# A change to a kernel

A Trainium2 kernel in raw Bass. Each change is traced through the code before it is run; then its result is given, and at the end why.

## The inputs

From the reference program:

~~~python
D_MODEL = 1024
BATCH = 1
SEQ = 256
DEPTH = 4
N_MIXERS = 3
GRID_W = 64
D_FF = 2816
NORM_EPS = 1e-6
HG_HEADS = 8
HG_DK = D_MODEL // HG_HEADS
HG_DV = D_MODEL // HG_HEADS
HG_CHUNK = 16
NA_HEADS = 16
NA_HEAD_DIM = D_MODEL // NA_HEADS
NA_WIN_R = 8
NA_WIN_C = 16
MLA_HEADS = 16
MLA_Q_LORA = 768
MLA_KV_LORA = 256
MLA_NOPE = 64
MLA_ROPE = 32
MLA_V = 64
ROPE_THETA = 10000.0
Q_BLOCK = 128
N_A = (DEPTH + 2) // 3
N_B = (DEPTH + 1) // 3
N_C = DEPTH // 3
NEG_INF = -1e30
DEPTH_2 = 2
HEAD_DIM = 64
CONV_CH = 256
CONV_K = 31
SC_CH = 256
SC_K = 3
SWA_Q_HEADS = 4
SWA_KV_HEADS = 2
WINDOW = 128
BLOCK = 128
FOX_HEADS = 4
N_BUCKETS = 32
MAX_DISTANCE = 128
N_BRANCH = 4
EPS = 1e-6
NEG_INF_2 = -1e30
SWA_COLS = (SWA_Q_HEADS + 2 * SWA_KV_HEADS) * HEAD_DIM
FOX_COLS = 3 * FOX_HEADS * HEAD_DIM + FOX_HEADS
SPLITS = tuple(int(s) for s in np.cumsum(_SIZES)[:-1])
IN_COLS = int(sum(_SIZES))
_drawn_inputs = setup_inputs
def setup_inputs(seed=0):
    out = dict(first_inputs(seed))
    for name, value in second_inputs(seed + 1).items():
        if name != "x":
            out[name + "_2"] = value
    return out
def setup_inputs(seed=0):
    import zlib
    import numpy as np
    out = dict(_drawn_inputs(seed))
    spreads = {}
    factors = {'na_q_norm': 8.0,
     'na_k_norm': 8.0,
     'mla_q_a_norm': 8.0,
     'mla_kv_a_norm': 8.0,
     'mla_q_norm': 8.0,
     'mla_k_norm': 8.0,
     'conf_dw_b_2': 4.549,
     'conf_ln_g_2': 45.752,
     'conf_ln_b_2': 113.125,
     'swa_q_norm_2': 50.442,
     'swa_k_norm_2': 56.626,
     'swa_sink_2': 200.0,
     'fox_q_norm_2': 54.164,
     'fox_k_norm_2': 58.955,
     'ffn2_norm_2': 12.257,
     'rel_bias_2': 49.096,
     'ffn1_norm_2': 8.0,
     'b_forget_2': 28.056,
     'mix_norm_2': 2.68}
    for name, (base, spread) in spreads.items():
        noise = np.random.default_rng([zlib.crc32(name.encode()), seed]).standard_normal(out[name].shape)
        drawn = base * np.exp(spread * noise) if base else spread * noise
        out[name] = __import__('jax').numpy.asarray(drawn.astype(out[name].dtype))
    for name, factor in factors.items():
        out[name] = (out[name] * factor).astype(out[name].dtype)
    return out
~~~

## The kernel

This version passes the check below. Parts that the changes do not touch are left out, as marked.

~~~python
from contextlib import ExitStack
import numpy as np
import concourse.bass as bass
from concourse import mybir
F32 = mybir.dt.float32
F32R = mybir.dt.float32r
BF16 = mybir.dt.bfloat16
U8 = mybir.dt.uint8
ACT = mybir.ActivationFunctionType
ALU = mybir.AluOpType
AX_X = mybir.AxisListType.X
P = 128
T = 256
# ... lines 14 to 21 left out
LOW = 3
# ... lines 23 to 25 left out
SLAB = TILES * P
NEG = -1e30
HG_HEADS = 8
HG_LAYERS = (0, 3)
HALVES = (1, 2, 4, 8, 16, 32, 64)
GROUP = HG_HEADS // 2
TREE_STEPS = ([("own", 0)] + [(n, 0) for n in range(7)] + [("own", 1), ("across", 0)] + [(n, 1) for n in range(6)]
# ... lines 33 to 36 left out
NA_HEADS = 16
NA_DIM = 64
# ... lines 39 to 41 left out
MLA_HEADS = 16
MLA_Q = 768
MLA_KV = 256
NOPE = 64
ROPE = 32
# ... lines 47 to 56 left out
MIXERS = ["hg", "na", "mla", "hg", "branches", "branches"]
def plan():
    at, out = 0, []
    for kind in MIXERS:
# ... lines 61 to 63 left out
        at = ffn2 + FFN_SLABS
# ... lines 65 to 67 left out
PARAMS = {}
def _params():
    at = 0
# ... lines 71 to 82 left out
N_PARAMS = _params()
CONSTS = {}
# ... lines 85 to 91 stand in the diff
        at += width
    return at
N_CONSTS = _consts()
# ... lines 95 to 98 left out
    def up(self, sem, n=1):
        self[sem] = self.get(sem, 0) + n
        return self[sem]
    def now(self, sem):
        return self.get(sem, 0)
def build(nc, W, PRM, CST, START, RPB, XIN, OUT, TOE_ROWS, TOE):
    ctx = ExitStack()
    with ctx:
        def sb(name, shape, dt=F32):
            return ctx.enter_context(nc.sbuf_tensor(name, shape, dt))
        def sem(name):
            return ctx.enter_context(nc.semaphore(name))
# ... lines 111 to 115 left out
        cst = sb("cst", [P, N_CONSTS])
# ... lines 117 to 119 left out
        gs = sb("gs", [P, 2, T])
        sg = sb("sg", [P, 2, T])
        ends = sb("ends", [P, 2 * KC, T], F32R)
# ... lines 123 to 125 left out
        rstd = sb("rstd", [P, T])
        rstdT = sb("rstdT", [P, TT])
# ... lines 128 to 133 stand in the diff
        oml = sb("oml", [P, 2, HG_HEADS])
        noml = sb("noml", [P, 2, HG_HEADS])
        lbt = sb("lbt", [P, 6 * HG_HEADS])
        zero16 = sb("zero16", [1, 4 * P], BF16)
        small = sb("small", [P, 8, 8])
        work = sb("work", [P, 10 * KC * T])
        acc = [ctx.enter_context(nc.psum_tensor(f"acc{i}", [P, 2, T], F32)) for i in range(4)]
        wide = ctx.enter_context(nc.psum_tensor("wide", [P, 4, 2, T], F32))
# ... lines 142 to 173 left out
        evac = sem("evac")
# ... lines 175 to 178 left out
        root_ready = sem("root_ready")
        spread_done = sem("spread_done")
# ... lines 181 to 183 left out
        guess_ready = sem("guess_ready")
# ... lines 185 to 211 left out
        def par(name, i=0, n=1, p=P):
            a, _ = PARAMS[name]
            return prm[0:p, a + i:a + i + n]
        def con(name, i=0, n=None, p=P):
            a, w = CONSTS[name]
            return cst[0:p, a + i:a + i + (w if n is None else n)]
        ident = con("ident")
        ones = con("ones")
        def region(at, n=1):
# ... lines 221 to 225 left out
        def backwards(ap):
            dims = [list(d) for d in ap.ap]
            step, n = dims[-1]
# ... lines 229 to 235 left out
        def halves(ap):
            return ap.rearrange("p a (b t) -> p (a b) t", b=2)
        def half64(h):
            return slice(64 * (h % 2), 64 * (h % 2) + 64)
# ... lines 240 to 249 left out
        hg_o, hg_sq = act3(0), act3(3)
# ... lines 251 to 255 left out
        squares_at = {"na": [bits(8, 2), bits(8, 3)], "branches": [bits(3, 0), bits(3, 1)]}
# ... lines 257 to 262 left out
        ml_krr, ml_sqr, ml_krot = act3(4)[:, 0, :], act3(4)[:, 1:5, :], act3(4)[:, 5, :]
        ml_rkv, ml_rq = act3(4)[:, 6, :], act3(4)[:, 7, :]
        ml_sqk, ml_qg = act3(0)[:, 0, :], act3(1)[:, 0:4, :]
        ml_v = region(6).rearrange("p (a n) -> p a n", a=TT)
        ml_sqn = act3(7)
# ... lines 268 to 287 left out
        def _(sp):
            half = SLAB // 2
# ... lines 290 to 305 left out
            sp.dma_start(raw[:, 0, 0:half], W[0][:, 0:half]).then_inc(first_half, 16)
            sp.dma_start(raw[:, 0, half:SLAB], W[0][:, half:SLAB]).then_inc(slab_loaded[0], 16)
            sp.dma_start(raw[:, 1, :], W[1]).then_inc(slab_loaded[1], 16)
            sp.dma_start(cst[:, :], CST).then_inc(consts_loaded, 16)
# ... lines 310 to 332 left out
        def _(pe):
# ... lines 334 to 347 left out
            def bank():
                n = n_prod[0]
                n_prod[0] += 1
                if n >= 2:
                    pe.wait_ge(evac, n - 1)
                return prod[n % 2]
# ... lines 354 to 392 left out
            def project(s, rhs=operand, **kw):
                slab_in(s)
                chunks(bank(), s, rhs, **kw).then_inc(slab_done, 1)
# ... lines 396 to 491 left out
            def attention(kind, heads, scores, values):
# ... lines 493 to 496 left out
                def step(i, between=None):
# ... lines 498 to 532 left out
            def hg(s):
# ... lines 534 to 537 left out
                def sums(name):
                    n = TREE_STEP[name]
                    if n >= 2:
                        kind, g = TREE_STEPS[n - 2]
                        if (kind, g) in COPIES:
                            pe.wait_ge(copied, b_copied + COPIES[kind, g])
                        elif kind == "out":
                            pe.wait_ge(mix_taken, b_out + g + 1)
                        else:
                            pe.wait_ge(tree_taken, b_taken + 7 * g + kind + 1)
# ... lines 548 to 552 left out
                def own_tokens(g):
                    pe.wait_ge(tree_ready, b_grown + GROWN["own", g])
# ... lines 555 to 559 left out
                def level(n, g):
                    half = HALVES[n]
# ... lines 562 to 592 left out
                def output_sums(g):
                    b = stat_bank()
# ... lines 595 to 610 stand in the diff
                    project(s + 6 + n)
                    level(n, 0)
                token_columns()
                out = [bank() for _ in range(TT)]
# ... lines 615 to 631 left out
                q0 = output_sums(0)
# ... lines 633 to 635 left out
                q1 = output_sums(1)
                output_spread(q0)
                output_spread(q1)
# ... lines 639 to 643 left out
                for j in range(1, 4):
                    project(s + 20 + j, mixed)
# ... lines 646 to 666 stand in the diff
                q, b = n_stat[0] % 2, stat_bank()
                for j in range(2, 5):
# ... lines 669 to 686 left out
                step = attention("na", NA_HEADS,
# ... lines 688 to 692 left out
                step(0)
                step(1)
                value_part(out, s + 11, 1)
                for i in range(2, NA_HEADS // 2 + 3):
                    step(i)
                pe.wait_ge(ot_ready, ot_base + NA_HEADS // 2)
# ... lines 699 to 707 stand in the diff
                c.up(mix_ready, 9 + 2)
                c.up(norm_ready, 1 + 4 + 2 + 2)
                def up(s):
                    project(s, mixed, k_chunks=6)
                def keys_and_values(s):
                    slab_in(s)
                    for u in range(2):
                        chunks(bank(), s, lambda k: mixed(6 + k), k_chunks=2, first=8 * u).then_inc(mid_done, 1)
# ... lines 716 to 721 left out
                def rotate(mixed_by_now, sources):
                    pe.wait_ge(mix_ready, mixes + mixed_by_now)
                    b = bank()
                    for i, src in enumerate(sources):
                        last = nc.tensor.matmul(b[:, i, :], con("rot"), src, start=True, stop=True)
                    last.then_inc(rot_done, 1)
# ... lines 728 to 748 stand in the diff
                project(s + 2)
                pe.wait_ge(sq_ready, c.up(sq_ready))
                stats([(ones, ml_sq[:, 6 + i, :]) for i in range(2)])
# ... lines 752 to 754 left out
                stats([(ones, ml_sq[:, i, :]) for i in range(MLA_Q // P)])
# ... lines 756 to 765 left out
                qk = key_sums()
                up(s + 8)
                q0, b = n_stat[0] % 2, stat_bank()
                query_sums(0, b, 0)
# ... lines 770 to 776 stand in the diff
                    pe.wait_ge(norm_ready, norms + 1 + g + 1)
                    spread_ropes(qk, g, [(i, acc[g][:, i, :]) for i in range(2)])
# ... lines 779 to 781 left out
                q1, b = n_stat[0] % 2, stat_bank()
                query_sums(1, b, 0)
                rotate(11, [ml_qg[:, 2 + i, :] for i in range(2)])
                pe.wait_ge(root_ready, c.up(root_ready))
                ropes = bank()
# ... lines 787 to 793 stand in the diff
                pe.wait_ge(evac, roped)
                step = attention("mla", MLA_HEADS,
                                 lambda h, tt: [(ml_qn[half64(h), h // 2, tt * P:(tt + 1) * P], ml_kn[half64(h), h // 2, :]),
                                                (ml_qr[part32(h), h // 4, tt * P:(tt + 1) * P], ml_kr[part32(h), h // 4, :])],
                                 lambda h, kt: ml_v[:, kt, h * 64:(h + 1) * 64])
                def second_half():
                    pe.wait_ge(root_ready, c.up(root_ready))
                    b = bank()
# ... lines 802 to 808 stand in the diff
                step(1)
                step(2)
                pe.wait_ge(var_ready, n_stat[0])
                step(3, second_half)
                for i in range(4, MLA_HEADS // 2 + 3):
                    step(i)
# ... lines 815 to 933 left out
        def _(act):
# ... lines 935 to 941 left out
            def root(width, rows=P):
                tables("natural_log_exp_and_others")
                q = n_stat[0] % 2
                n_stat[0] += 1
                act.wait_ge(var_ready, c.up(var_ready))
                nc.scalar.activation(guess[0:rows, q, 0:width], var[0:rows, q, 0:width], ACT.Ln).then_inc(act_step, 1)
                act.wait_ge(act_step, c.up(act_step))
                nc.scalar.activation(guess[0:rows, q, 0:width], guess[0:rows, q, 0:width], ACT.Exp, scale=-0.5).then_inc(guess_ready, 1)
# ... lines 950 to 967 left out
            def complete(gain, signal, s=None):
                for j in range(4):
                    act.wait_ge(signal, c.up(signal))
# ... lines 971 to 1016 left out
            def attention(heads, kind):
# ... lines 1018 to 1020 left out
                def step(i):
# ... lines 1022 to 1037 left out
            def hg(s, which, gain):
# ... lines 1039 to 1101 left out
                    ahead(s + 13 + n)
                    sigmoid(sg[:, :, :], gs[:, :, :])
# ... lines 1104 to 1112 stand in the diff
                complete(gain, evac, s + 20)
            def head_square(kind, j, src, taken=None):
# ... lines 1115 to 1117 left out
                square(squares_at[kind][j % 2], src)
            def na(s, gain):
                root(T)
                base = c.now(sq_taken)
                taken = {2: base + 1, 3: base + 2, 4: base + 3, 6: base + 4, 7: base + 5}
                for j in range(8):
# ... lines 1124 to 1134 stand in the diff
                step = attention(NA_HEADS, "na")
                step(0)
                step(1)
                ahead(s + 11)
                for i in range(2, NA_HEADS // 2 + 3):
                    step(i)
                complete(gain, evac, s + 12)
            def mla(s, gain):
# ... lines 1143 to 1164 left out
                evacuated_square(ml_sqk, ml_krr)
                for j in range(2):
                    for u in range(2):
                        m = 2 * j + u
                        evacuated_square(ml_sqn[:, 2 * m:2 * m + 2, :], ml_kn[:, 2 * m:2 * m + 2, :])
                        c.up(evac)
                    ahead(s + 5 + j)
                    if j == 0:
# ... lines 1173 to 1179 stand in the diff
                evacuated_square(ml_sqn[:, 2:4, :], ml_qn[:, 2:4, :])
# ... lines 1181 to 1187 stand in the diff
                evacuated_square(ml_sqn[:, 6:8, :], ml_qn[:, 6:8, :])
                ahead(s + 12)
# ... lines 1190 to 1196 stand in the diff
            def branches(s, gain, l):
                act.wait_ge(toe_kept, 16)
                act.dma_start(toe, TOE).then_inc(toe_loaded, 16)
                root(T)
                base = c.now(sq_taken)
                for j in range(4):
                    src = (br_q[:, 0:2, :], br_k[:, 0:2, :], br_q[:, 2:4, :], br_k[:, 2:4, :])[j]
                    ahead(s + j)
# ... lines 1205 to 1211 stand in the diff
                act.wait_ge(act_step, c.up(act_step))
                nc.scalar.activation(br_l, br_l, ACT.Ln, bias=con("ones", 0, 1, FOX_HEADS)).then_inc(log_ready, 1)
# ... lines 1214 to 1232 left out
                def turned(i):
                    for u in range(2):
                        act.wait_ge(t_done, c.up(t_done))
                        nc.scalar.activation(probsT[u], acc[2 * (i % 2) + u][:, :, :], ACT.Copy).then_inc(pt_ready, 1)
# ... lines 1237 to 1304 left out
            half = SLAB // 2
            act.wait_ge(first_half, 16)
            nc.scalar.activation(high[:, 0, 0:half], raw[:, 0, 0:half], ACT.Copy).then_inc(first_high, 1)
            act.wait_ge(slab_loaded[0], 16)
            nc.scalar.activation(high[:, 0, half:SLAB], raw[:, 0, half:SLAB], ACT.Copy).then_inc(high_ready, 1)
# ... lines 1310 to 1328 left out
        def _(dve):
# ... lines 1330 to 1333 left out
            def link(ins):
                ins.then_inc(vec_step, 1)
                dve.wait_ge(vec_step, c.up(vec_step))
            def own(ins, signal):
                ins.then_inc(signal, 1)
                dve.wait_ge(signal, c.up(signal))
# ... lines 1340 to 1347 left out
            def low_of(s, i=None):
                dve.wait_ge(high_ready, s + 1 if i is None else i * TURN + (s + 1))
                v.tensor_tensor(low[:, s % LOW, :], raw[:, s % RAW, :], high[:, s % HIGH, :].bitcast(F32),
                                ALU.subtract).then_inc(low_ready, 1)
            def lows(s, n=1):
                for j in range(s + LOW, s + n + LOW):
                    if j < SLABS + SPARE:
                        dve.wait_ge(slab_done, j + 1 - LOW)
                        low_of(j)
            def half_low(s, part, signal):
                if s >= LOW:
                    dve.wait_ge(slab_done, s + 1 - LOW)
                cols = slice(part * SLAB // 2, (part + 1) * SLAB // 2)
                v.tensor_tensor(low[:, s % LOW, cols], raw[:, s % RAW, cols], high[:, s % HIGH, cols].bitcast(F32),
                                ALU.subtract).then_inc(signal, 1)
            def variance(width, n, factor=1.0, rows=P):
                q = n_stat[0] % 2
                n_stat[0] += 1
                dve.wait_ge(stat_done, c.up(stat_done))
                v.tensor_scalar(var[0:rows, q, 0:width], stat[q][0:rows, :, :].rearrange("p a t -> p (a t)")[:, 0:width],
                                factor / n, factor * EPS, ALU.mult, ALU.add).then_inc(var_ready, 1)
                c.up(var_ready)
                return q
            def inverse_root(q, width, out=None, signal=None, rows=P):
                dve.wait_ge(guess_ready, c.up(guess_ready))
                y, w, t = guess[0:rows, q, 0:width], var[0:rows, q, 0:width], newt[0:rows, 0:width]
                out = y if out is None else out
                link(v.scalar_tensor_tensor(t, y, -0.5, y, ALU.mult, ALU.mult))
# ... lines 1376 to 1381 stand in the diff
                                       ALU.mult, ALU.subtract).then_inc(xg_ready, 1)
            def split(src, at, n, signal, out=None):
                h, rest = out or (xh, xl)
                link(v.tensor_copy(h[:, at:at + n, :], src))
                own(v.tensor_tensor(rest[:, at:at + n, :], src, h[:, at:at + n, :].bitcast(F32), ALU.subtract), signal)
            def low_part(chunk, gain):
                dve.wait_ge(xh_ready, c.up(xh_ready))
                v.scalar_tensor_tensor(xl[:, chunk, :], x[:, chunk, :], par(gain, chunk), xh[:, chunk, :].bitcast(F32),
                                       ALU.mult, ALU.subtract).then_inc(xg_ready, 1)
            def token_norm(s, low_early=False):
# ... lines 1392 to 1397 left out
                v.tensor_tensor(sqsum, x_squares[:, 0, :], x_squares[:, 1, :], ALU.add).then_inc(sum_ready, 1)
                if not low_early:
                    half_low(s + 1, 1, low_ready)
                if s == 0:
                    dve.wait_ge(toe_row, 1)
                    v.tensor_copy(toe_rows, acc[0][0:SWA_HEADS, :, :].rearrange("p a t -> p (a t)")).then_inc(toe_rows_done, 1)
                q = variance(T, D)
                dve.wait_ge(high_ready, s + 3)
                if s + 2 >= LOW:
                    dve.wait_ge(slab_done, s + 3 - LOW)
# ... lines 1408 to 1425 left out
            def residual(s, gain):
                for j in range(4):
                    b = product(s + j)
                    pair = x[:, 2 * j:2 * j + 2, :]
                    v.tensor_tensor(pair, pair, b[:, :, :], ALU.add).then_inc(evac, 1)
# ... lines 1431 to 1438 left out
            def ffn(s0, gain, low_early, between=None):
# ... lines 1440 to 1463 left out
                with dve.Fori(0, (FI - 1) // 2) as i:
                    for u in range(2):
# ... lines 1466 to 1470 left out
                        v.tensor_tensor(gs[:, :, :], gates[:, :, 0, :], gs[:, :, :], ALU.add).then_inc(vec_step, 1)
# ... lines 1472 to 1476 left out
                        scale_by_token()
# ... lines 1478 to 1483 stand in the diff
                        dve.wait_ge(vec_step, i * 10 + (t0 + 5 * u + 4))
# ... lines 1485 to 1491 stand in the diff
                c.up(rest_copied, 2 * (FI - 1))
                n_prod[0] += 2 * (FI - 1)
                for j in range(4):
# ... lines 1495 to 1499 left out
                    ins = v.scalar_tensor_tensor(pair, acc[j][:, :, :], 0.5, pair, ALU.mult, ALU.add)
# ... lines 1501 to 1510 left out
            def attention(heads, kind, scale=None, bias=None):
                probs, _ = buffers[kind]
                pairs = heads // 2
                def largest(h):
                    st, b = small[:, h % 4, :], acc[h % 4][:, :, :]
                    dve.wait_ge(s_done, c.up(s_done))
                    if bias is not None:
                        added = bias(h)
                        k = added.shape[-1]
                        rows = b.rearrange("p a (r k) -> p (a r) k", k=k)
# ... lines 1521 to 1529 left out
                def step(i):
# ... lines 1531 to 1541 left out
            def head_norms(outs):
                for j, (out, gain) in enumerate(outs):
                    dve.wait_ge(spread_done, c.up(spread_done))
                    v.scalar_tensor_tensor(out, out, par(gain), acc[j][:, :, :], ALU.mult, ALU.mult).then_inc(norm_ready, 1)
                    c.up(norm_ready)
            def hg(s, which, gain):
# ... lines 1548 to 1570 left out
                def grow(n, g):
                    half = HALVES[n]
# ... lines 1573 to 1595 left out
                    if n == 0:
                        dve.wait_ge(copied, b_copied + COPIES["own", g])
# ... lines 1598 to 1610 left out
                def gated_outputs(g):
                    n = TREE_STEP["out", g]
                    dve.wait_ge(vec_step, c.now(vec_step))
                    for i in range(2):
                        b = 2 * g + i
                        dve.wait_ge(sq_ready, c.up(sq_ready))
                        last = v.scalar_tensor_tensor(hg_o[:, 2 * b:2 * b + 2, :], acc[2 * (n % 2) + i][:, :, :],
# ... lines 1618 to 1624 stand in the diff
                        pair = slice(2 * b, 2 * b + 2)
                        dve.wait_ge(spread_done, c.up(spread_done))
                        y = prod[n_prod[0] % 2]
                        n_prod[0] += 1
                        own(v.tensor_tensor(hg_o[:, pair, :], hg_o[:, pair, :], y[:, :, :], ALU.mult), evac)
                        link(v.tensor_copy(oh[:, pair, :], hg_o[:, pair, :]))
# ... lines 1631 to 1671 left out
            def na(s, gain):
                token_norm(s)
                def pair(out, m):
                    return out[:, 2 * m:2 * m + 2, :]
# ... lines 1676 to 1693 stand in the diff
                dve.wait_ge(bias_masked, NA_HEADS)
                step = attention(NA_HEADS, "na", NA_DIM ** -0.5, lambda h: backwards(na_b[:, h].rearrange("p a r k -> p (a r) k")))
                step(0)
                step(1)
                values(s + 11, na_v, 2 * T, 2 * T)
                lows(s + 10)
                step(2)
# ... lines 1701 to 1704 left out
            def mla(s, gain):
# ... lines 1706 to 1726 left out
                def normed(out, gain, bank, signal=norm_ready):
                    dve.wait_ge(spread_done, c.up(spread_done))
                    if gain is None:
                        ins = v.tensor_tensor(out, out, bank[:, :, :], ALU.mult)
                    else:
                        ins = v.scalar_tensor_tensor(out, out, par(gain), bank[:, :, :], ALU.mult, ALU.mult)
                    ins.then_inc(signal, 1)
# ... lines 1734 to 1759 left out
                for j in range(2):
# ... lines 1761 to 1764 left out
                    if j == 0:
                        rotation(ml_kr[:, 0:1, :], act3(4)[:, 5:6, :], 1)
                        inverse_root(latent_root, T, ml_rq)
                    lows(s + 5 + j)
# ... lines 1769 to 1777 stand in the diff
                for m in range(4):
                    normed(pair(ml_kn, m), "mla_kn", acc[m])
                evacuated(pair(ml_qn, 1), product(s + 9), ml_rq)
                lows(s + 9)
                for g in range(2):
# ... lines 1783 to 1792 stand in the diff
                dve.wait_ge(sq_ready, c.up(sq_ready, 3))
                rotation(pair(ml_qg, 1), pair(ml_qr, 1), 2)
# ... lines 1795 to 1797 left out
                for m in range(2):
                    normed(pair(ml_qn, m), "mla_qn", acc[2 + m])
# ... lines 1800 to 1810 stand in the diff
                    n_prod[0] += 1
                    normed(*((pair(ml_qr, 1), None, b) if j == 0 else (pair(ml_qn, 1 + j), "mla_qn", b)), signal=evac)
                for i in range(3, MLA_HEADS // 2 + 4):
                    step(i)
                residual(s + 13, gain)
            def branches(s, l, gain):
# ... lines 1817 to 1822 left out
                for j in range(5):
                    if j < 4:
                        scaled(pairs[j][0], product(s + j)[:, :, :])
                    else:
# ... lines 1827 to 1835 stand in the diff
                link(v.tensor_scalar(br_x, br_x, par(f"bf{l}", 0, 1, FOX_HEADS), None, ALU.add))
                link(v.tensor_scalar(br_ncum, br_x, -1.0, None, ALU.mult))
                own(v.tensor_tensor(br_cum, br_x, br_ncum, ALU.max), aux_ready)
                dve.wait_ge(log_ready, c.up(log_ready))
                link(v.scalar_tensor_tensor(br_x, br_x, 0.0, br_l, ALU.min, ALU.subtract))
                link(v.tensor_tensor_scan(br_l, con("ones", 0, 1, FOX_HEADS).to_broadcast([FOX_HEADS, T]), br_x, 0.0, ALU.mult, ALU.add))
# ... lines 1842 to 1844 left out
                probs, _ = buffers["branches"]
# ... lines 1846 to 2015 left out
            half_low(0, 1, low_ready)
# ... lines 2017 to 2022 stand in the diff
                link(v.tensor_tensor(rest, lbt[:, n:2 * n], lbt[:, 2 * n:3 * n], ALU.add))
                link(v.tensor_tensor(rest, rest, lbt[:, 3 * n:4 * n], ALU.add))
                link(v.tensor_tensor(whole, rest, lbt[:, 0:n], ALU.add))
                link(v.reciprocal(whole, whole))
                link(v.tensor_tensor(lbs[:, 1, :], rest, whole, ALU.mult))
                link(v.memset(lbs[:, 0, :], 0.0))
                link(v.tensor_scalar(oml[:, :, :], lbs[:, :, :], -1.0, 1.0, ALU.mult, ALU.add))
                link(v.tensor_scalar(noml[:, :, :], lbs[:, :, :], -1.0, None, ALU.add))
# ... lines 2031 to 2046 left out
        def _(pool):
            pool.wait_ge(start_loaded, 16)
            pool.wait_ge(toe_loaded, 16 * TT)
            for tt in range(TT):
                nc.gpsimd.tensor_tensor(toe[:, tt, :, :], toe[:, tt, :, :],
                                        over(start_const[:, SWMASK + tt * T:SWMASK + (tt + 1) * T], SWA_HEADS),
                                        ALU.add).then_inc(toe_masked, 1)
            pool.wait_ge(consts_loaded, 16)
            pool.wait_ge(bias_loaded, 16 * 16)
            for h in range(NA_HEADS):
                b = na_b[:, h].rearrange("p a r k -> p (a r) k")
                nc.gpsimd.tensor_tensor(b, b, over(con("namask"), 4 * TT), ALU.add).then_inc(bias_masked, 1)
            steps = 0
            for l in range(LAYERS_2):
                s = STAGES[LAYERS_1 + l][1]
                pool.wait_ge(low_ready, s + 8 + LOW + 1)
                out = br_conv[:, 1, :]
                nc.gpsimd.tensor_scalar(out, br_u[:, 1, 0:T], par(f"dw{l}", CONV_K), par(f"dwb{l}", 1), ALU.mult, ALU.add).then_inc(pool_step, 1)
                steps += 1
                for k in range(1, CONV_K):
# ... lines 2067 to 2069 left out
                    ins = nc.gpsimd.tensor_tensor(out, out, br_tap, ALU.add)
# ... lines 2071 to 2076 left out
                for br in (1, 2):
                    pool.wait_ge(low_ready, s + 24 + br + LOW + 1)
                    if br == 2:
                        pool.wait_ge(added, 2 * l + 1)
                    nc.gpsimd.tensor_tensor(br_m, br_m, act3(4 + br), ALU.add).then_inc(added, 1)
def tiles(w, k_chunks, width=P):
# ... lines 2083 to 2085 left out
    at = 0
# ... lines 2087 to 2093 left out
def token_major(stream, s, w, k_per_slab):
    rows = w.reshape(-1, P, w.shape[1])
    for j in range(0, len(rows), k_per_slab):
        fill(stream, s + j // k_per_slab, list(rows[j:j + k_per_slab]))
def ffn_slabs(stream, s, w_gate, w_up, w_down):
# ... lines 2099 to 2103 left out
    for i, (kind, f) in enumerate(order):
# ... lines 2105 to 2107 left out
        else:
            features(stream, s + i, (w_gate if kind == "g" else w_up)[:, f * n:(f + 1) * n])
def constants():
    c = np.zeros((P, N_CONSTS), np.float32)
    start = np.zeros((P, N_START), np.float32)
    def put(name, a):
        at, w = CONSTS[name]
        c[:a.shape[0], at:at + a.shape[1]] = a
    i = np.arange(P)
# ... lines 2117 to 2126 stand in the diff
        if o % ROPE < half:
            rot[o + half, o] = -1.0
        else:
            rot[o - half, o] = 1.0
    put("rot", rot)
    freq = np.float32(10000.0) ** (-np.arange(half, dtype=np.float32) / np.float32(half))
    ang = t.astype(np.float32)[None] * freq.astype(np.float32)[:, None]
    put("cos", np.tile(np.cos(ang.astype(np.float32)), (P // half, 1)))
    put("sin", np.tile(np.sin(ang.astype(np.float32)), (P // half, 1)))
# ... lines 2136 to 2138 left out
    put("namask", np.tile(np.where(inside, 0.0, NEG), (2, 1))[:, ::-1])
# ... lines 2140 to 2162 left out
def layout(z):
    stream = np.zeros((SLABS + SPARE, P, SLAB), np.float32)
    prm = np.zeros((P, N_PARAMS), np.float32)
    def put(name, a):
        at, w = PARAMS[name]
        prm[:a.shape[0], at:at + a.shape[1]] = a
# ... lines 2169 to 2172 left out
    for layer, (s1, sm, s2) in enumerate(STAGES):
# ... lines 2174 to 2185 left out
        kind = MIXERS[layer]
# ... lines 2187 to 2222 left out
        else:
# ... lines 2224 to 2248 left out
            put(f"sink{l2}", np.tile(z["swa_sink_2"][l2][None], (P, 1)))
# ... lines 2250 to 2254 left out
    for n in "qk":
        g = z[f"mla_{n}_norm"][0]
        put(f"mla_{n}n", twice(g[:NOPE]))
        put(f"mla_{n}r", np.tile(g[NOPE:], 4)[:, None])
# ... lines 2259 to 2283 left out
~~~

## The check

Each version is built for the chip and then run in the instruction-level simulator with its race detector on. The run must end, and the outputs must be finite and agree with the reference within bounds. A version can fail by a data race, a semaphore race, a deadlock, NaN or inf, wrong values, a read of memory that it has not written, or a refusal by the build. The simulator fills memory that was never written with NaN and refuses most reads of bytes that still belong to an earlier tile.

## Change 1, to the kernel above

~~~diff
--- before.py
+++ after.py
@@ -85,7 +85,7 @@
 def _consts():
     at = 0
     for name, width in (
-        [("ident", P), ("ones", P), ("heads", 38), ("whole", 38), ("ropes", 36), ("spread", 4 * P), ("rot", P)]
+        [("ident", P), ("ones", P), ("heads", 70), ("whole", 70), ("ropes", 68), ("spread", 4 * P), ("rot", P), ("remainder", 1)]
         + [("cos", T), ("sin", T), ("namask", GRID_W), ("fxmask", TT * T), ("select", FOX_HEADS)]
     ):
         CONSTS[name] = (at, width)
@@ -128,6 +128,8 @@
         var = sb("var", [P, 2, T])
         guess = sb("guess", [P, 2, T])
         newt = sb("newt", [P, 2 * T])
+        roots = sb("roots", [P, 2, T], F32R)
+        select = sb("select", [P, 4 * P], F32R)
         sqsum = newt[:, 0:T]
         hid = newt.rearrange("p (a t) -> p a t", a=2)
         lbs = sb("lbs", [P, 2, HG_HEADS])
@@ -595,16 +597,13 @@
                     for j in range(2):
                         pe.wait_ge(sq_ready, c.up(sq_ready))
                         for i in range(2):
-                            at = 2 * j + i
-                            last = nc.tensor.matmul(b[0:32, 0, :], con("whole", 6 - 2 * at, 32), hg_sq[:, GROUP * g + at, :],
-                                                    start=(at == 0), stop=(at == 3))
+                            last = nc.tensor.matmul(b[half64(i), 0, :], con("whole", 6 - 2 * j, 64), hg_sq[:, GROUP * g + 2 * j + i, :],
+                                                    start=(j == 0), stop=(j == 1))
                     last.then_inc(stat_done, 1)
                     return (n_stat[0] - 1) % 2
                 def output_spread(q):
                     pe.wait_ge(root_ready, c.up(root_ready))
-                    for j in range(2):
-                        b = bank()
-                        spread(q, [(2 * j + i, b[:, i, :]) for i in range(2)])
+                    spread_pairs(q, 0, [bank() for _ in range(2)])
                 own_tokens(0)
                 level(0, 0)
                 for n in range(1, 6):
@@ -646,21 +645,21 @@
             def head_sums(kind, j, b):
                 pe.wait_ge(sq_ready, c.up(sq_ready))
                 for i in range(2):
-                    g, at = (2 * j + i) // 4, (2 * j + i) % 4
-                    last = nc.tensor.matmul(b[32 * g:32 * g + 32, 0, :], con("heads", 6 - 2 * at, 32), squares_at[kind][j % 2][:, i, :],
-                                            start=(at == 0), stop=(at == 3))
+                    last = nc.tensor.matmul(b[half64(i), 0, :], con("heads", 6 - 2 * j, 64), squares_at[kind][j % 2][:, i, :],
+                                            start=(j == 0), stop=(j == 3))
                 last.then_inc(stat_done if j == 3 else sq_taken, 1)
-            def spread(q, chunks_out):
-                for chunk, out in chunks_out:
-                    g, at = chunk // 4, chunk % 4
-                    a, _ = CONSTS["spread"]
-                    rows = slice(32 * g, 32 * g + 8)
-                    last = nc.tensor.matmul(out, cst[rows, a + at * P:a + (at + 1) * P], guess[rows, q, 0:T], start=True, stop=True)
-                last.then_inc(spread_done, 1)
+            def spread(q, g, at, out, step=1):
+                rows = half64(g)
+                return nc.tensor.matmul(out, select[rows, step * at * P:step * (at + 1) * P:step], roots[rows, q, :], start=True, stop=True)
+            def spread_pairs(q, j, banks):
+                for b, i in ((0, 0), (1, 1), (0, 1), (1, 0)):
+                    last = spread(q, i, j + b, banks[b][:, i, :])
+                    if b != i:
+                        last.then_inc(spread_done, 1)
             def spread_heads(q):
                 pe.wait_ge(root_ready, c.up(root_ready))
-                for j in range(4):
-                    spread(q, [(2 * j + i, acc[j][:, i, :]) for i in range(2)])
+                for j in (0, 2):
+                    spread_pairs(q, j, acc[j:j + 2])
             def na(s):
                 opening(s, False)
                 normed = c.now(norm_ready)
@@ -699,9 +698,11 @@
                 out_projection(s + 12)
             def spread_ropes(q, g, chunks_out):
                 for at, out in chunks_out:
-                    a, _ = CONSTS["spread"]
-                    rows = slice(32 * g, 32 * g + 8)
-                    last = nc.tensor.matmul(out, cst[rows, a + 2 * P * at:a + 2 * P * (at + 1):2], guess[rows, q, 0:T], start=True, stop=True)
+                    last = spread(q, g, at, out, 2)
+                last.then_inc(spread_done, 1)
+            def spread_latent(q, chunks_out):
+                for chunk, out in chunks_out:
+                    last = spread(q, chunk // 4, chunk % 4, out)
                 last.then_inc(spread_done, 1)
             def mla(s):
                 mixes, norms = c.now(mix_ready), c.now(norm_ready)
@@ -728,21 +729,22 @@
                 def key_sums():
                     q, b = n_stat[0] % 2, stat_bank()
                     pe.wait_ge(sq_ready, c.up(sq_ready, 5))
+                    for at in range(4):
+                        for g in range(2):
+                            nc.tensor.matmul(b[half64(g), 0, :], con("heads", 6 - 2 * at, 64), ml_sqn[:, 4 * g + at, :],
+                                             start=(at == 0), stop=False)
                     for g in range(2):
-                        for at in range(4):
-                            nc.tensor.matmul(b[32 * g:32 * g + 32, 0, :], con("heads", 6 - 2 * at, 32), ml_sqn[:, 4 * g + at, :],
-                                             start=(at == 0), stop=False)
-                        last = nc.tensor.matmul(b[32 * g:32 * g + 32, 0, :], ones[0:ROPE, 0:32], ml_sqk[0:ROPE, :], start=False, stop=True)
+                        last = nc.tensor.matmul(b[half64(g), 0, :], ones[0:ROPE, 0:64], ml_sqk[0:ROPE, :], start=False, stop=True)
                     last.then_inc(stat_done, 1)
                     return q
                 def query_sums(half, b, part):
                     pe.wait_ge(sq_ready, c.up(sq_ready))
                     for i in range(2):
                         if part == 0:
-                            nc.tensor.matmul(b[0:32, 0, :], con("ropes", 4 - 4 * i, 32), ml_sqr[:, 2 * half + i, :], start=(i == 0), stop=False)
+                            nc.tensor.matmul(b[0:64, 0, :], con("ropes", 4 - 4 * i, 64), ml_sqr[:, 2 * half + i, :], start=(i == 0), stop=False)
                         else:
                             at = 2 * part - 2 + i
-                            last = nc.tensor.matmul(b[0:32, 0, :], con("heads", 6 - 2 * at, 32), ml_sqn[:, 4 * half + at, :], start=False, stop=(at == 3))
+                            last = nc.tensor.matmul(b[0:64, 0, :], con("heads", 6 - 2 * at, 64), ml_sqn[:, 4 * half + at, :], start=False, stop=(at == 3))
                     if part == 2:
                         last.then_inc(stat_done, 1)
                 opening(s, False)
@@ -770,7 +772,7 @@
                 rotate(10, [ml_qg[:, i, :] for i in range(2)])
                 pe.wait_ge(root_ready, c.up(root_ready))
                 for j in range(4):
-                    spread(qk, [(2 * j + i, acc[j][:, i, :]) for i in range(2)])
+                    spread_latent(qk, [(2 * j + i, acc[j][:, i, :]) for i in range(2)])
                 up(s + 9)
                 query_sums(0, b, 1)
                 for g in range(2):
@@ -787,7 +789,7 @@
                 roped = n_prod[0]
                 spread_ropes(q0, 0, [(i, ropes[:, i, :]) for i in range(2)])
                 for j in range(2):
-                    spread(q0, [(2 * j + i, acc[2 + j][:, i, :]) for i in range(2)])
+                    spread_latent(q0, [(2 * j + i, acc[2 + j][:, i, :]) for i in range(2)])
                 up(s + 12)
                 query_sums(1, b, 1)
                 pe.wait_ge(norm_ready, norms + 1 + 4 + 2 + 2)
@@ -802,7 +804,7 @@
                     spread_ropes(q1, 0, [(i, b[:, i, :]) for i in range(2)])
                     for j in range(2):
                         b = bank()
-                        spread(q1, [(2 * j + i, b[:, i, :]) for i in range(2)])
+                        spread_latent(q1, [(2 * j + i, b[:, i, :]) for i in range(2)])
                     pe.wait_ge(evac, n_prod[0])
                 step(0)
                 query_sums(1, b, 2)
@@ -1104,9 +1106,9 @@
                 tables("natural_log_exp_and_others")
                 output_squares(0)
                 copy(("across", 1), hg_ao)
-                root(T, 32)
+                root(T)
                 output_squares(1)
-                root(T, 32)
+                root(T)
                 c.up(evac, 4)
                 c.up(tree_ready, len(GROWN))
                 c.up(tree_done, len(TREE_STEPS))
@@ -1124,11 +1126,11 @@
                     ahead(s + j)
                     head_square("na", j, (na_q if j < 4 else na_k)[:, 2 * (j % 4):2 * (j % 4) + 2, :], taken.get(j))
                     if j == 4:
-                        root(T, 64)
+                        root(T)
                 c.up(sq_taken, 6)
                 c.up(var_ready)
                 ahead(s + 8)
-                root(T, 64)
+                root(T)
                 n_stat[0] += 1
                 c.up(evac, 4)
                 ahead(s + 9, 2)
@@ -1173,7 +1175,7 @@
                         c.up(evac)
                 ahead(s + 7)
                 evacuated_square(ml_sqr[:, 0:2, :], ml_qr[:, 0:2, :])
-                root(T, 64)
+                root(T)
                 ahead(s + 8)
                 evacuated_square(ml_sqn[:, 0:2, :], ml_qn[:, 0:2, :])
                 c.up(evac)
@@ -1181,7 +1183,7 @@
                 ahead(s + 9)
                 ahead(s + 10)
                 evacuated_square(ml_sqr[:, 2:4, :], ml_qr[:, 2:4, :])
-                root(T, 32)
+                root(T, 64)
                 ahead(s + 11)
                 evacuated_square(ml_sqn[:, 4:6, :], ml_qn[:, 4:6, :])
                 c.up(evac, 2)
@@ -1190,7 +1192,7 @@
                 c.up(evac, 3)
                 step = attention(MLA_HEADS, "mla")
                 step(0)
-                root(T, 32)
+                root(T, 64)
                 for i in range(1, MLA_HEADS // 2 + 3):
                     step(i)
                 complete(gain, evac, s + 13)
@@ -1205,7 +1207,7 @@
                     head_square("branches", j, src, base + j - 1 if j >= 2 else None)
                 c.up(sq_taken, 3)
                 ahead(s + 4)
-                root(T, 64)
+                root(T)
                 ahead(s + 5, 2)
                 act.wait_ge(aux_ready, c.up(aux_ready))
                 nc.scalar.activation(br_l, br_cum, ACT.Exp, scale=-1.0).then_inc(act_step, 1)
@@ -1376,6 +1378,15 @@
                 link(v.tensor_tensor(t, t, w, ALU.mult))
                 own(v.scalar_tensor_tensor(out, t, 1.5, y, ALU.add, ALU.mult), signal or vec_step)
                 return out
+            def head_roots(q, rows=P):
+                dve.wait_ge(guess_ready, c.up(guess_ready))
+                y, w, t, root = guess[0:rows, q, :], var[0:rows, q, :], newt[0:rows, 0:T], newt[0:rows, T:2 * T]
+                both = roots[0:rows, q, :]
+                link(v.scalar_tensor_tensor(t, y, -0.5, y, ALU.mult, ALU.mult))
+                link(v.tensor_tensor(t, t, w, ALU.mult))
+                v.scalar_tensor_tensor(root, t, 1.5, y, ALU.add, ALU.mult)
+                link(v.scalar_tensor_tensor(both, t, 1.5, y, ALU.add, ALU.mult))
+                own(v.scalar_tensor_tensor(both, both.bitcast(F32), con("remainder", p=rows), root, ALU.mult, ALU.add), root_ready)
             def next_norm(chunk, gain):
                 link(v.tensor_scalar(xh[:, chunk, :], x[:, chunk, :], par(gain, chunk), None, ALU.mult))
                 v.scalar_tensor_tensor(xl[:, chunk, :], x[:, chunk, :], par(gain, chunk), xh[:, chunk, :].bitcast(F32),
@@ -1478,6 +1489,7 @@
                         low_of(s + LOW, i)
                         dve.wait_ge(rest_copied, i * 4 + (r0 + 2 * u + 2))
                         v.tensor_tensor(hid[:, :, :], ups[:, :, 0, :], hid[:, :, :], ALU.add).then_inc(evac, 1)
+                        low_of(s + 1 + LOW, i)
                         dve.wait_ge(vec_step, i * 10 + (t0 + 5 * u + 3))
                         dve.wait_ge(evac, i * 4 + (e0 + 2 * u + 2))
                         v.tensor_tensor(hid[:, :, :], hid[:, :, :], sg[:, :, :], ALU.mult).then_inc(vec_step, 1)
@@ -1485,7 +1497,6 @@
                         split_hidden(1 - u)
                         dve.wait_ge(vec_step, i * 10 + (t0 + 5 * u + 5))
                         split_rest(1 - u)
-                        low_of(s + 1 + LOW, i)
                 c.up(evac, 2 * (FI - 1))
                 c.up(sig_ready, FI - 1)
                 c.up(vec_step, 5 * (FI - 1))
@@ -1618,7 +1629,7 @@
                                                       par(f"hg_g{HG_LAYERS[which]}"), hg_sg[b], ALU.mult, ALU.mult)
                     own(last, mix_taken)
                 def output_root():
-                    inverse_root(variance(T, P, rows=32), T, signal=root_ready, rows=32)
+                    head_roots(variance(T, P))
                 def normed_outputs(g):
                     for i in range(2):
                         b = 2 * g + i
@@ -1676,18 +1687,18 @@
                 for j in range(8):
                     scaled(pair(na_q if j < 4 else na_k, j % 4), product(s + j)[:, :, :])
                     if j == 4:
-                        q = variance(T, NA_DIM, rows=64)
+                        q = variance(T, NA_DIM)
                     if j == 5:
-                        inverse_root(q, T, signal=root_ready, rows=64)
+                        head_roots(q)
                     if j == 7:
                         head_norms([(pair(na_q, m), "na_q") for m in range(4)])
                     lows(s + j)
                 c.up(sq_ready, 8)
                 columns(q)
                 lows(s + 8)
-                k = variance(T, NA_DIM, rows=64)
+                k = variance(T, NA_DIM)
                 n_stat[0] += 1
-                inverse_root(k, T, signal=root_ready, rows=64)
+                head_roots(k)
                 values(s + 9, na_v, 2 * T, 0)
                 lows(s + 9)
                 head_norms([(pair(na_k, m), "na_k") for m in range(4)])
@@ -1769,9 +1780,9 @@
                 evacuated(pair(ml_qr, 0), product(s + 7), ml_rq)
                 gained(0)
                 lows(s + 7)
-                k = variance(T, NOPE + ROPE, rows=64)
+                k = variance(T, NOPE + ROPE)
                 evacuated(pair(ml_qn, 0), product(s + 8), ml_rq)
-                inverse_root(k, T, signal=root_ready, rows=64)
+                head_roots(k)
                 lows(s + 8)
                 dve.wait_ge(sq_ready, c.up(sq_ready, 1 + 3 + 1 + 4 + 1))
                 rotation(pair(ml_qg, 0), pair(ml_qr, 0), 2)
@@ -1783,10 +1794,10 @@
                     dve.wait_ge(spread_done, c.up(spread_done))
                     v.tensor_tensor(pair(ml_kr, g), over(ml_krot, 2), acc[g][:, :, :], ALU.mult).then_inc(norm_ready, 1)
                     c.up(norm_ready)
-                q = variance(T, NOPE + ROPE, float(NOPE + ROPE), rows=32)
+                q = variance(T, NOPE + ROPE, float(NOPE + ROPE), rows=64)
                 evacuated(pair(ml_qr, 1), product(s + 10), ml_rq)
                 gained(1)
-                inverse_root(q, T, signal=root_ready, rows=32)
+                head_roots(q, 64)
                 lows(s + 10)
                 evacuated(pair(ml_qn, 2), product(s + 11), ml_rq)
                 lows(s + 11)
@@ -1800,11 +1811,11 @@
                 evacuated(pair(ml_qn, 3), product(s + 12), ml_rq)
                 step = attention(MLA_HEADS, "mla")
                 step(0)
-                q = variance(T, NOPE + ROPE, float(NOPE + ROPE), rows=32)
+                q = variance(T, NOPE + ROPE, float(NOPE + ROPE), rows=64)
                 lows(s + 12)
                 c.up(sq_ready, 2)
                 step(1)
-                inverse_root(q, T, signal=root_ready, rows=32)
+                head_roots(q, 64)
                 step(2)
                 for j in range(3):
                     b = prod[n_prod[0] % 2]
@@ -1827,9 +1838,9 @@
                         own(v.tensor_tensor(br_x, product(s + 4)[0:FOX_HEADS, 0, :], rstd[0:FOX_HEADS, :], ALU.mult), evac)
                     lows(s + j)
                 c.up(sq_ready, 4)
-                q = variance(T, 64, rows=64)
+                q = variance(T, 64)
                 columns()
-                inverse_root(q, T, signal=root_ready, rows=64)
+                head_roots(q)
                 values(s + 6, br_v, 3 * P)
                 lows(s + 5, 2)
                 head_norms(pairs)
@@ -2017,6 +2028,7 @@
             def tables_of_start():
                 dve.wait_ge(consts_loaded, 16)
                 dve.wait_ge(start_loaded, 16)
+                v.tensor_copy(select[:, :], con("spread"))
                 link(v.tensor_copy(levels.rearrange("p n t -> p (n t)"), start_const[:, LEVELS:N_START]))
                 dve.wait_ge(lb_exp, 1)
                 rest, whole = lbt[:, 4 * n:5 * n], lbt[:, 5 * n:6 * n]
@@ -2117,10 +2129,11 @@
     t = np.arange(T)
     put("ident", np.eye(P))
     put("ones", np.ones((P, P)))
-    put("heads", (i[:, None] // 64 + 6 == np.arange(38)[None]) * 1.0)
-    put("whole", (np.arange(38)[None] // 2 == 3) * np.ones((P, 1)))
+    put("heads", ((i[:, None] // 64 + 6) % 32 == np.arange(70)[None] % 32) * 1.0)
+    put("whole", (np.arange(70)[None] % 32 // 2 == 3) * np.ones((P, 1)))
     put("spread", (i[:, None] % 32 == np.arange(4 * P)[None] // 64) * 1.0)
-    put("ropes", (i[:, None] // ROPE + 4 == np.arange(36)[None]) * 1.0)
+    put("ropes", (i[:, None] // ROPE + 4 == np.arange(68)[None] % 32) * 1.0)
+    put("remainder", -1.0 * (i[:, None] % 64 >= 32))
     half = ROPE // 2
     rot = np.zeros((P, P))
     for o in range(P):
~~~

### Trace

1. Hunks in order.
 - `_consts`: heads/whole 38→70, ropes 36→68, new `remainder` of width 1.
 - New SBUF `roots` [P,2,T] F32R and `select` [P,4P] F32R.
 - `output_sums`/`output_spread`: stat rows move to `half64(i)`, and two `bank()` calls come together.
 - `head_sums`, `spread`, `spread_pairs`, `spread_heads`: 64-row halves, `spread_done` on two of four matmuls.
 - `spread_ropes`, new `spread_latent`, `key_sums`, `query_sums`, and their mla call sites.
 - ACT `root` row counts.
 - DVE `head_roots` uses `newt` T:2T and `roots`, and signals `root_ready`.
 - ffn loop: `low_of(s + 1 + LOW, i)` moves up.
 - `variance`/`head_roots` row counts in hg, na, mla and branches.
 - `tables_of_start` writes `select`; the host constants change.

2. Constant ranges. The largest reads are `con("heads", 6, 64)`, ending at 70, and `con("ropes", 4, 64)`, ending at 68. For j=3 the heads start is 0 and the end is 64. All lie inside the widths.

3. Heads contents. Output row m reads column 6-2j+m, and is 1 where (p//64+6)%32 equals that column %32, so m%32 = 2j + p//64. With j=0, p=70: m=1 and 33. With j=3: m=6,7 and 38,39. Each sum therefore appears twice in a half, 32 rows apart. `whole` accepts column%32 in {6,7}, giving m%32 = 2j, 2j+1. `ropes`: m%32 = 4i + p//32, so i=1 gives 4..7. The placement agrees with `spread`, where row%32 == column//64.

4. Does one group's start clear another's sum, now that halves interleave? In `head_sums`, i=0 writes partitions 0-63 and i=1 writes 64-127 of one bank, with start at j=0 for each. The Trainium skill's PSUM page says the clear covers the bank times the quadrants written, and that groups in different quadrants are independent. Quadrants 0,1 and 2,3 are disjoint. `key_sums` interleaves the same way and ends with the `ones[0:ROPE, 0:64]` matmul for each half. That adds the rope sum to both copies, as needed.

5. Unwritten rows? na, branches, hg and the mla keys call `variance` over 128 rows, and both halves are written. Query statistics write 0:64, with `rows=64`, `root(T, 64)` and `head_roots(q, 64)`; their spreads use g=0 only. Rows without a head hold a sum of 0 (or the rope sum), the variance adds EPS, and the roots stay finite. Select's zeros multiply finite values, so no NaN arises.

6. `head_roots` arithmetic. The first `both` is the root rounded to F32R. The second instruction computes both*remainder + root. For rows%64<32 this is 0*high+root, rounded again to high; for the others it is root-high, the low part. `select` has ones in rows r and r+32 of a half, so the matmul adds high+low. F32R precision is recovered. `remainder` is width 1 with `p=rows`, fp32, a legal [P,1] scalar.

7. Ordering in `head_roots`. The `root` write has no increment, and is followed by `link(... both ...)` on the same engine. The Trainium skill says VectorE's queue is strict FIFO, and the vector page warns that a read-after-write still wants a semaphore. The link waits for the later instruction's completion, which follows the earlier's. That gives both the wait and an intervening instruction. The final `own(..., root_ready)` counts one, as `inverse_root` did. vec_step gains a third link, counted by `c.up` inside `link`; the Fori uses base `t0`. This closes provided no other engine counts vec_step, and none printed does.

8. Who writes `select` first? `v.tensor_copy(select[:, :], con("spread"))` follows the wait on consts_loaded. Its next neighbour is linked, and PE reads `select` only after `root_ready`, incremented later by DVE. The same function makes lbs, which hg layer 0 needs before its output root.

9. Is `roots[q]` overwritten while PE reads it? In mla, qk has index n, q0 n+1 and q1 n+2, so q1 reuses qk's slot. Before q1's `head_roots`, DVE waited spread_done for the key ropes in the g loop, the last qk readers on PE. In na the key statistic takes the other slot from the queries. hg's two outputs alternate, and later users follow `spread_done` waits in the norms. Old readers of `guess` on PE are gone from the printed spreads, so that buffer's hazards only shrink.

10. Chunk mapping. `spread_pairs(q, j, banks)` writes `banks[b][:, i, :]` from half i, slot j+b, which is chunk 2(j+b)+i. That is where `head_sums` put chunk 2j+i. For hg, head 2b+i of the group lands in pair b, slot i. For mla, half g slot at holds chunk 4g+at, and `spread_latent` uses chunk//4, chunk%4. Ropes with at=1 use columns 256..511 step 2, so column//64 = 4..7. All agree.

11. Do two row tiles collide in one PSUM bank? The order is (b,i) = (0,0),(1,1),(0,1),(1,0). Matmul 1 is row half 0 to bank 0; 2 is half 1 to bank 1; 3 is half 1 to bank 0; 4 is half 0 to bank 1. The skill's PSUM page calls different row tiles in one bank at once a collision. Neighbours 1 and 2 use different banks. Matmul 3 shares its rows with 2, so it must stream after 2, and 1 ends before 2 by the in-order completion on the TensorE page. Matmul 4 starts no earlier than 3, hence past 2; its possible partner 3 writes the other bank. From j=0 to j=2 the fourth and the next first share half 0. `spread_latent` keeps one half per bank. How strictly the simulator judges this pairing is not stated, which leaves some risk.

12. `spread_done`. Increments sit on matmul 3 (bank 0 complete) and 4 (bank 1 complete): two per call, four in `spread_heads`, matching head_norms' four waits in acc order. While DVE reads bank 0, matmul 4 writes bank 1.

13. Can `output_spread` deadlock by taking both banks first? Banks n and n+1 wait for evac n-1 and n, which concern products n-2 and n-1, both older than this call. The second call waits up to n+2, both supplied by `normed_outputs(0)`, whose spread_done counts the first call has already made.

14. Moved `low_of(s + 1 + LOW, i)`. It overwrites the low slot of slab s+1, whose PE reader is finished because the preceding lines wait `rest_copied` and read `ups`. It waits high_ready for that slab. ACT's loop body is left out, so whether ACT needs the later hid product first cannot be read. No printed line makes it do so, and `low_of(s + LOW, i)` has a like wait just above.

15. Space: roots 2048 B, select 2048 B, consts 97*4 = 388 B, total 4484 B per partition. The full sum cannot be formed. F32R operands on both matmul sides match and are written by VectorE as F32R. Strided stationary reads stay within 512 columns.

16. Forecast: numbers, counts and slot reuse hold. The riskiest new access is the two row halves sharing a bank in `spread_pairs`, closed by the order `((0, 0), (1, 1), (0, 1), (1, 0))`. Remaining doubt lies in space and in the ffn move. A pass is expected.

Verdict before the run: it passes the check (chance of passing: 80 in 100).

### Result

The version failed with a data race.

~~~text
PsumBankConflict: PSUM bank conflict (core 0): PE WRITE(wide) and the earlier PE WRITE(wide) both use PSUM bank 4, partitions 0-31, and nothing orders them: the earlier instruction is PE instruction #2339 and engine PE is only synchronized with PE instructions through #2334. PSUM collision: two Tensor Engine matmuls from different row tiles (stationary operands at SBUF partitions 0 and 64, tiling mode 64x128) write the same PSUM bank quadrant (partitions 0-127 and 0-127) without ordering. The PE array runs different row tiles of one tiling mode concurrently; on trn2 this is NRT error 1004 (PSUM_COLLISION) at 4 or more fp32 columns per matmul and silently wrong sums at 1-2 columns.
Prior Instruction I-1804 :  PE Matmult wait:S[evac]>=42 out=[dt.float32@wide_set:[[2048, 128], [1, 256]]] in=[dt.float32r@roots_set+256:[[512, 64], [1, 256]], dt.float32r@select_set:[[512, 64], [1, 128]]] start_tensor_calc=True stop_tensor_calc=True tile_size=(64, 128) tile_position=(0, 0) 
Current Instruction I-1806 :  PE Matmult out=[dt.float32@wide_set+256:[[2048, 128], [1, 256]]] in=[dt.float32r@roots_set+33024:[[512, 64], [1, 256]], dt.float32r@select_set+32768:[[512, 64], [1, 128]]] start_tensor_calc=True stop_tensor_calc=True tile_size=(64, 128) tile_position=(64, 0)  update:S[spread_done]++1
~~~

## Trying a fix

The message pairs the prior write I-1804 (`evac` wait at 42, row tile (0, 0), `wide` columns 0-255) with I-1806 (row tile (64, 0), columns 256-511, update of `spread_done`). These are the first and third matmuls of `spread_pairs`, entries (0, 0) and (0, 1), called from `output_spread`. Both write bank 4. PE is synchronized only through #2334, before #2339, so step 11's in-order completion supplies no ordering between row tiles. The change put chunks 2j and 2j+1 in opposite halves, though one bank holds both. A repair must order the two writes or give each bank one row tile. Placing chunk pair m in half m % 2 gives the latter without a new wait and keeps the halves alternating between banks. `head_sums`, `output_sums` and `spread_pairs` must all move; `spread_heads` would meet the same fault in `acc`.

~~~diff
--- before.py
+++ after.py
@@ -598,6 +598,6 @@
                         pe.wait_ge(sq_ready, c.up(sq_ready))
                         for i in range(2):
-                            last = nc.tensor.matmul(b[half64(i), 0, :], con("whole", 6 - 2 * j, 64), hg_sq[:, GROUP * g + 2 * j + i, :],
-                                                    start=(j == 0), stop=(j == 1))
+                            last = nc.tensor.matmul(b[half64(j), 0, :], con("whole", 6 - 2 * i, 64), hg_sq[:, GROUP * g + 2 * j + i, :],
+                                                    start=(i == 0), stop=(i == 1))
                     last.then_inc(stat_done, 1)
                     return (n_stat[0] - 1) % 2
@@ -646,6 +646,7 @@
                 pe.wait_ge(sq_ready, c.up(sq_ready))
                 for i in range(2):
-                    last = nc.tensor.matmul(b[half64(i), 0, :], con("heads", 6 - 2 * j, 64), squares_at[kind][j % 2][:, i, :],
-                                            start=(j == 0), stop=(j == 3))
+                    at = 2 * (j // 2) + i
+                    last = nc.tensor.matmul(b[half64(j), 0, :], con("heads", 6 - 2 * at, 64), squares_at[kind][j % 2][:, i, :],
+                                            start=(at == 0), stop=(at == 3))
                 last.then_inc(stat_done if j == 3 else sq_taken, 1)
             def spread(q, g, at, out, step=1):
@@ -653,7 +654,7 @@
                 return nc.tensor.matmul(out, select[rows, step * at * P:step * (at + 1) * P:step], roots[rows, q, :], start=True, stop=True)
             def spread_pairs(q, j, banks):
-                for b, i in ((0, 0), (1, 1), (0, 1), (1, 0)):
-                    last = spread(q, i, j + b, banks[b][:, i, :])
-                    if b != i:
+                for b, i in ((0, 0), (1, 0), (0, 1), (1, 1)):
+                    last = spread(q, b, j + i, banks[b][:, i, :])
+                    if i == 1:
                         last.then_inc(spread_done, 1)
             def spread_heads(q):
~~~

Each bank in `spread_pairs` now has one row half: bank b takes half b, slot j + i, exactly where the sums put chunk 2(j + b) + i. Neighbouring matmuls use opposite halves and different banks. The `spread_done` count and bank order, `con` ranges and space are unchanged. Each half of the sums starts once, at slot 0. The risk is a left-out reader of the head layout, or a fault after this early stop, such as the moved `low_of`; neither looks likely. Chance of passing: 82 in 100.

The patched version passed the check.

The pass bears out that one row half per bank closes the fault, in `acc` as well as in the banks of `output_spread`. It is a cure: no wait is added, and `spread_pairs` alternates halves. It gives up the alternation of output halves in `head_sums` and `output_sums`, where the two matmuls of one `j` now write one half; `key_sums` keeps it. The three hunks were only run together, and the patched version was not run on a chip.

## Why change 1 failed

The deciding rule comes from the message: matmuls of different row tiles of one tiling mode that write one bank quadrant need an ordering. The Trainium skill's PSUM page likewise leaves this synchronization to software. A matmul issued between the two is no such ordering. Before the change, chunks 2j and 2j+1 shared a row group, so within one set of spreads each bank received a single row tile.

Harm on a chip is unclear (not run). Overlapping row tiles do collide on trn2. Here the TensorE page's in-order completion, and rows that (0, 1) shares with the matmul before it, may keep the writes apart.

The trace in hindsight. Step 11 reached the right pair and closed it wrongly: "Matmul 3 shares its rows with 2, so it must stream after 2, and 1 ends before 2". It built an order out of in-order completion and array occupancy. It passed matmul 4 against matmul 2 on the same argument, though these too are different row halves writing one bank (bank 1 of the pair) with no wait between them. Looking for a wait inside `spread_pairs`, which holds only matmuls and increments, would have exposed the gap. Step 11 noted that the simulator's strictness was unknown, yet step 16 called the matter closed by the order tuple.

Step 10 checked that the sums and the spreads agree on where a chunk lies, and they did. The same mapping also decides which row tile writes which bank. The patched version keeps that agreement and moves both sides together.

The counts in steps 2, 12 and 15, including 4484 bytes, hold.

To carry over. When a change moves matmul operands to different start partitions, list for each PSUM bank quadrant the row tiles that write it. Writes from two different row tiles of one tiling mode need an ordering, such as a semaphore wait on the completion of the first. The check does not accept a matmul placed between them as an ordering.
